# A change to a kernel

A Trainium2 kernel in Tile for eight cores. Each change is traced through the code before it is run; then its result is given, and at the end why.

## The inputs

From the reference program:

~~~python
D_MODEL = 1024
BATCH = 1
SEQ = 512
DEPTH = 1
N_META = 16
BLOCK_Q = 128
DIFF_HEADS = 8
DIFF_HEAD_DIM = 64
DIFF_V_DIM = 2 * DIFF_HEAD_DIM
DIFF_QK = DIFF_HEADS * 2 * DIFF_HEAD_DIM
DIFF_WIDTH = DIFF_HEADS * DIFF_V_DIM
SB_HEADS = 16
SB_HEAD_DIM = 64
SB_WIDTH = SB_HEADS * SB_HEAD_DIM
IN_SIZES = [DIFF_QK, DIFF_QK, DIFF_WIDTH, DIFF_WIDTH,
            SB_WIDTH, SB_WIDTH, SB_WIDTH, SB_WIDTH,
            D_MODEL, D_MODEL]
IN_OFFSETS = [int(v) for v in np.cumsum(IN_SIZES)[:-1]]
N_IN = int(sum(IN_SIZES))
DN_ALPHA = (2.0 * DEPTH) ** 0.25
DN_BETA = (8.0 * DEPTH) ** -0.25
LN_EPS = 1e-5
RMS_EPS = 1e-5
kernel_name = 'hybrid_diffattn_stickbreaking_gated_merge'
_drawn_inputs = setup_float32
def setup_float32(seed: int = 0) -> dict:
    key = jax.random.key(0)
    ks = jax.random.split(key, 14)
    f32 = jnp.float32
    x = jax.random.normal(ks[0], (BATCH, SEQ, D_MODEL), f32)
    meta_tokens = jax.random.normal(ks[1], (N_META, D_MODEL), f32)
    emb_ln_g = 1.0 + 0.02 * jax.random.normal(ks[2], (D_MODEL,), f32)
    emb_ln_b = 0.02 * jax.random.normal(ks[3], (D_MODEL,), f32)
    col_scale = np.concatenate([np.full((n,), DN_BETA if i in (2, 6) else 1.0, np.float32)
                                for i, n in enumerate(IN_SIZES)])
    w_in = jax.random.normal(ks[4], (DEPTH, D_MODEL, N_IN), f32) * (D_MODEL ** -0.5) * jnp.asarray(col_scale)
    b_gate = 0.01 * jax.random.normal(ks[5], (DEPTH, 2, D_MODEL), f32)
    diff_lambda = 0.1 * jax.random.normal(ks[6], (DEPTH, 4, DIFF_HEAD_DIM), f32)
    diff_subln_g = 1.0 + 0.02 * jax.random.normal(ks[7], (DEPTH, DIFF_V_DIM), f32)
    w_br_diff = jax.random.normal(ks[8], (DEPTH, DIFF_WIDTH, D_MODEL), f32) * (DIFF_WIDTH ** -0.5) * DN_BETA
    w_br_sb = jax.random.normal(ks[9], (DEPTH, SB_WIDTH, D_MODEL), f32) * (SB_WIDTH ** -0.5) * DN_BETA
    w_out = jax.random.normal(ks[10], (DEPTH, D_MODEL, D_MODEL), f32) * (D_MODEL ** -0.5) * DN_BETA
    ln_g = 1.0 + 0.02 * jax.random.normal(ks[11], (DEPTH, D_MODEL), f32)
    ln_b = 0.02 * jax.random.normal(ks[12], (DEPTH, D_MODEL), f32)
    return {'x': x, 'meta_tokens': meta_tokens, 'emb_ln_g': emb_ln_g, 'emb_ln_b': emb_ln_b,
            'w_in': w_in, 'b_gate': b_gate, 'diff_lambda': diff_lambda, 'diff_subln_g': diff_subln_g,
            'w_br_diff': w_br_diff, 'w_br_sb': w_br_sb, 'w_out': w_out, 'ln_g': ln_g, 'ln_b': ln_b}
def setup_float32(seed=0):
    import zlib
    import numpy as np
    out = dict(_drawn_inputs(seed))
    spreads = {}
    factors = {'meta_tokens': 4.293,
     'emb_ln_g': 2.765,
     'emb_ln_b': 2.734,
     'b_gate': 34.679,
     'diff_lambda': 5.519,
     'diff_subln_g': 34.807,
     'ln_g': 7.984,
     'ln_b': 8.168}
    for name, (base, spread) in spreads.items():
        noise = np.random.default_rng([zlib.crc32(name.encode()), seed]).standard_normal(out[name].shape)
        drawn = base * np.exp(spread * noise) if base else spread * noise
        out[name] = __import__('jax').numpy.asarray(drawn.astype(out[name].dtype))
    for name, factor in factors.items():
        out[name] = (out[name] * factor).astype(out[name].dtype)
    return out
def setup_inputs():
    return {k: jnp.asarray(v).astype(jnp.bfloat16) for k, v in setup_float32(0).items()}
~~~

## The kernel

This version passes the check below.

~~~python
import numpy as np
import ml_dtypes
from concourse import mybir, bass
from concourse.libnrt import PhysicalAddress
from concourse.replica_groups import get_dma_mask_from_physical, logical_to_physical_core_id
AF = mybir.ActivationFunctionType
ALU = mybir.AluOpType
bf = mybir.dt.bfloat16
f32 = mybir.dt.float32
f32r = mybir.dt.float32r
EPS = 1e-5
ALPHA = 2.0 ** 0.25
NEG = -1e30
GROUPS = [list(range(8))]
Q0 = [max(0, 128 * j - 16) for j in range(5)]
NC = [512 - q for q in Q0]
OFF = [0, 512, 912, 1184, 1328]
def input_shard_spec():
    return {}
def _consts():
    p = np.arange(128)
    ident = np.eye(128, dtype=np.float32)
    negtri = -(p[:, None] >= p[None, :]).astype(np.float32)
    c = np.arange(144)
    mask = np.where(p[:, None] < c[None, :], 0.0, NEG).astype(np.float32)
    grp = 0.125 * (p[:, None] // 8 == p[None, :] // 8).astype(np.float32)
    blob = np.concatenate([ident, negtri, mask, grp], axis=1).astype(ml_dtypes.bfloat16)
    same = (p[:, None] % 64 == p[None, :] % 64).astype(np.float32)
    sign = np.where(p < 64, 0.5, -0.5).astype(np.float32)
    fold = np.concatenate([0.5 * same, same * sign[:, None], ident], axis=1).astype(np.float32)
    slopes = 2.0 ** (-8.0 * np.arange(1, 9) / 8)
    alibi = (slopes[:, None] * np.arange(528)[None, :]).astype(np.float32)
    return blob, fold, alibi
def gather_route(node, to, frm):
    d = logical_to_physical_core_id(to, node, trn_type="TRN2")
    f = logical_to_physical_core_id(frm, node, trn_type="TRN2")
    return PhysicalAddress.from_phys(d), get_dma_mask_from_physical(f, d)
def kernel(tc, ins, outs):
    nc = tc.nc
    out = outs[0]
    x = ins["x"]
    pid = nc.partition_id()
    blob_h, fold_h, alibi_h = _consts()
    blob_d = nc.inline_tensor(blob_h, name="cblob")
    fold_d = nc.inline_tensor(fold_h, name="cfold")
    alibi_d = nc.inline_tensor(alibi_h, name="calibi")
    import contextlib
    es = contextlib.ExitStack()
    ET = mybir.EngineType
    with es:
        es.enter_context(nc.allow_non_contiguous_dma(reason="column blocks"))
        sb = es.enter_context(tc.sbuf_pool(name="sb", bufs=1))
        wk = es.enter_context(tc.sbuf_pool(name="wk", bufs=3))
        w2 = es.enter_context(tc.sbuf_pool(name="w2", bufs=2))
        sm = es.enter_context(tc.sbuf_pool(name="sm", bufs=8))
        pp = es.enter_context(tc.psum_pool(name="pp", bufs=8))
        def pt():
            return pp.tile([128, 512], f32, name="p")
        def ptb():
            return pp.tile([128, 1024], bf, name="p")
        xt = [sb.tile([128, 1024], bf, name=f"x{j}") for j in range(4)]
        x4 = sb.tile([128, 128], bf, name="x4")
        blob = sb.tile([128, 528], bf, name="blob")
        rows = sb.tile([16, 128], bf, name="rows")
        rows2 = sb.tile([3, 128], bf, name="rows2")
        nc.gpsimd.dma_start(out=xt[0][0:16, :], in_=ins["meta_tokens"][:, :])
        nc.sync.dma_start(out=xt[1][:, :], in_=x[0, 112:240, :])
        nc.scalar.dma_start(out=xt[0][16:128, :], in_=x[0, 0:112, :])
        nc.sync.dma_start(out=xt[2][:, :], in_=x[0, 240:368, :])
        nc.scalar.dma_start(out=xt[3][:, :], in_=x[0, 368:496, :])
        nc.sync.dma_start(out=x4[:], in_=x[0, 496:512, :].rearrange("r (k p) -> (r k) p", p=128))
        nc.gpsimd.dma_start(out=blob[:], in_=blob_d[:, :])
        nc.gpsimd.dma_start(out=rows[0:8, :], in_=ins["emb_ln_g"].rearrange("(k p) -> k p", p=128))
        nc.gpsimd.dma_start(out=rows[8:16, :], in_=ins["emb_ln_b"].rearrange("(k p) -> k p", p=128))
        ident = blob[:, 0:128]
        maskneg = blob[:, 256:400]
        wv_ = ins["w_in"][0].rearrange("(k p) (b c) -> p k b c", p=128, b=10)
        wblk = {}
        def load_w(b):
            t = sb.tile([128, 8, 128], bf, name=f"w{b}")
            nc.sync.dma_start(out=t[:], in_=wv_[:, :, b, bass.ds(pid * 128, 128)])
            wblk[b] = t
        load_w(4)
        load_w(5)
        load_w(0)
        load_w(1)
        wvt = sb.tile([128, 8, 2, 128], bf, name="wvt")
        nc.sync.dma_start(out=wvt[:, :, 1, :], in_=wv_[:, :, 6, bass.ds(pid * 128, 128)])
        nc.sync.dma_start(out=wvt[:, :, 0, :], in_=wv_[:, :, 2, bass.ds(pid * 128, 128)])
        nc.sync.dma_start(out=rows2[0:1, :], in_=ins["diff_subln_g"][:, :])
        nc.sync.dma_start(out=rows2[1:3, :], in_=ins["b_gate"][0, :, bass.ds(pid * 128, 128)])
        Bt = sb.tile([128, 528], f32, name="Bt")
        nc.sync.dma_start(out=Bt[:], in_=alibi_d[bass.ds(pid, 1), :].to_broadcast([128, 528]))
        lp = sb.tile([128, 4, 64], bf, name="lp")
        nc.sync.dma_start(out=lp[:], in_=ins["diff_lambda"][0:1].to_broadcast([128, 4, 64]))
        load_w(3)
        load_w(7)
        fold = sb.tile([128, 384], f32, name="fold")
        nc.sync.dma_start(out=fold[:], in_=fold_d[:, :])
        xr = sb.tile([128, 512], bf, name="xr")
        rowg = {}
        for nm in ("emb_ln_g", "emb_ln_b", "ln_g", "ln_b"):
            rowg[nm] = sb.tile([128, 512], bf, name="r" + nm)
        for h in range(2):
            hs = slice(64 * h, 64 * h + 64)
            cs = slice(512 * h, 512 * h + 512)
            nc.sync.dma_start(out=xr[hs, :], in_=x[0, bass.ds(pid * 64, 64), cs])
            for nm in rowg:
                v = ins[nm] if len(ins[nm].shape) == 1 else ins[nm][0]
                nc.sync.dma_start(out=rowg[nm][hs, :], in_=v[cs].partition_broadcast(64))
        load_w(8)
        load_w(9)
        wtail = {}
        for nm in ("w_br_sb", "w_br_diff", "w_out"):
            t = sb.tile([128, 8, 1024], bf, name="t" + nm)
            wtail[nm] = t
        def load_tail(nm):
            src = ins[nm][0].rearrange("(k p) c -> p k c", p=128)
            for hh in range(2):
                nc.sync.dma_start(out=wtail[nm][:, 4 * hh:4 * hh + 4, :], in_=src[:, 4 * hh:4 * hh + 4, :])
        load_tail("w_br_sb")
        load_tail("w_br_diff")
        load_tail("w_out")
        hT = sb.tile([128, 8, 528], bf, name="hT")
        mhalf = sb.tile([128, 1], f32, name="mhalf")
        m1 = sb.tile([128, 128], f32, name="m1")
        grp = sb.tile([128, 128], f32, name="grp")
        negtri = sb.tile([128, 128], f32r, name="negtri")
        negones = sb.tile([128, 128], f32r, name="negones")
        def rsqrt_pool(dst, src, n=128, neg=False):
            e = sm.tile([128, 1], f32, name="rsq")
            nc.gpsimd.tensor_scalar(e[:n], src, -1.0 if neg else 1.0, EPS, op0=ALU.mult, op1=ALU.add)
            nc.gpsimd.tensor_tensor(dst, e[:n], mhalf[:n], op=ALU.pow)
        warm = sb.tile([128, 512], bf, name="warm")
        nc.vector.memset(warm[:], 0.0)
        wact = sb.tile([128, 1], bf, name="wact")
        es.enter_context(tc.manual_schedule(engines={ET.DVE, ET.Activation, ET.Pool, ET.PE}))
        if True:
            nc.gpsimd.memset(mhalf[:], -0.5)
            nc.gpsimd.memset(m1[:], -1.0)
            nc.gpsimd.tensor_copy(negones[:], m1[:])
            nc.scalar.activation(wact[:], warm[:, 0:1], AF.Softplus)
            wp = pt()
            mean, rstd = {}, {}
            junk = sb.tile([128, 1024], bf, name="junk")
            def stats_dve(j, between=None):
                st = sm.tile([128, 2, 6], f32, name="st")
                nc.vector.bn_stats(st[:, 0, :], xt[j][:, 0:512])
                nc.vector.bn_stats(st[:, 1, :], xt[j][:, 512:1024])
                if between:
                    between()
                mv = sm.tile([128, 2], f32, name="mv")
                nc.vector.bn_aggr(mv[:], st[:].rearrange("p a b -> p (a b)"))
                mean[j] = mv[:, 0:1]
                rstd[j] = sm.tile([128, 1], f32, name="rs")
                rsqrt_pool(rstd[j][:], mv[:, 1:2])
            asum = {}
            def stats_act(j):
                asum[j] = sm.tile([128, 2], f32, name="as")
                nc.scalar.activation(junk[:], xt[j][:], AF.Identity, scale=1.0 / 1024, accum_out=asum[j][:, 0:1])
                nc.scalar.activation(junk[:], xt[j][:], AF.Square, scale=1.0 / 32, accum_out=asum[j][:, 1:2])
            def stats_fin(j):
                m2 = asum[j]
                nv = sm.tile([128, 1], f32, name="nv")
                nc.vector.scalar_tensor_tensor(nv[:], m2[:, 0:1], m2[:, 0:1], m2[:, 1:2], op0=ALU.mult, op1=ALU.subtract)
                mean[j] = m2[:, 0:1]
                rstd[j] = sm.tile([128, 1], f32, name="rs")
                rsqrt_pool(rstd[j][:], nv[:], neg=True)
            xh = {}
            def apply(j):
                xh[j] = sb.tile([128, 1024], bf, name=f"xh{j}")
                nc.vector.tensor_scalar(xh[j][:], xt[j][:], mean[j], rstd[j][:], op0=ALU.subtract, op1=ALU.mult)
            tp = {}
            BK = [(0, 0), (1, 0), (0, 1), (1, 1), (0, 2), (1, 2), (0, 3), (1, 3)]
            def warmup(n):
                for _ in range(n):
                    nc.tensor.matmul(wp[:], lhsT=warm[:, 0:128], rhs=warm[:], start=True, stop=True)
            def transp(j):
                g = j // 2
                if g not in tp:
                    tp[g] = (ptb(), ptb())
                for k in range(8):
                    b, o = BK[k]
                    o = 256 * o + 128 * (j % 2)
                    nc.tensor.transpose(tp[g][b][:, o:o + 128], xh[j][:, 128 * k:128 * k + 128], ident)
            def evac(g, k):
                b, o = BK[k]
                src = tp[g][b][:, 256 * o:256 * o + 256]
                dst = hT[:, k, 256 * g:256 * g + 256]
                if b == 1:
                    nc.scalar.activation(dst, src, AF.Identity, bias=cols[:, 8 + k:9 + k], scale=cols[:, k:k + 1])
                else:
                    nc.vector.tensor_scalar(dst, src, cols[:, k:k + 1], cols[:, 8 + k:9 + k], op0=ALU.mult, op1=ALU.add)
            warmup(14)
            stats_act(0)
            stats_dve(1)
            stats_act(3)
            stats_dve(2)
            apply(1)
            transp(1)
            warmup(3)
            stats_fin(0)
            nc.gpsimd.tensor_copy(grp[:], blob[:, 400:528])
            apply(2)
            transp(2)
            misc = ptb()
            rowp = misc[:, 0:16]
            nc.tensor.transpose(rowp, rows[:, :], ident[:16, :16])
            st4 = sm.tile([128, 6], f32, name="st4")
            mv4 = sm.tile([128, 2], f32, name="mv4")
            nc.vector.bn_stats(st4[:], x4[:])
            nc.vector.bn_aggr(mv4[:], st4[:])
            apply(0)
            transp(0)
            stats_fin(3)
            cols = sb.tile([128, 16], f32, name="cols")
            nc.vector.tensor_copy(cols[:], rowp)
            nc.vector.scalar_tensor_tensor(mv4[:, 1:2], mv4[:, 0:1], mv4[:, 0:1], mv4[:, 1:2], op0=ALU.mult, op1=ALU.add)
            ps4 = wp[:, 0:2]
            nc.tensor.matmul(ps4, lhsT=grp[:], rhs=mv4[:], start=True, stop=True)
            def projT(w, pieces, dst_ps, ks=range(8)):
                for (c0, c1, d) in pieces:
                    for k in ks:
                        nc.tensor.matmul(dst_ps[:, d:d + c1 - c0], lhsT=w[:, k, :], rhs=hT[:, k, c0:c1], start=(k == 0), stop=(k == 7))
            QF, KF, KC = (16, 528, 0), (0, 512, 0), (512, 528, 0)
            pq = pt()
            evac(0, 0)
            evac(0, 1)
            apply(3)
            for k in range(2, 8):
                evac(0, k)
            projT(wblk[4], [(16, 256, 0)], pq, range(4))
            transp(3)
            projT(wblk[4], [(16, 256, 0)], pq, range(4, 8))
            m4 = sm.tile([128, 2], f32, name="m4")
            nc.vector.tensor_copy(m4[:], ps4)
            nv4 = sm.tile([128, 1], f32, name="nv4")
            nc.vector.scalar_tensor_tensor(nv4[:], m4[:, 0:1], m4[:, 0:1], m4[:, 1:2], op0=ALU.mult, op1=ALU.subtract)
            rs4 = sm.tile([128, 1], f32, name="rs4")
            rsqrt_pool(rs4[:], nv4[:], neg=True)
            for k in range(6):
                evac(1, k)
            pk, pk2 = pt(), pt()
            projT(wblk[5], [(0, 256, 0)], pk)
            xh4 = sb.tile([128, 128], bf, name="xh4")
            nc.vector.tensor_scalar(xh4[:], x4[:], m4[:, 0:1], rs4[:], op0=ALU.subtract, op1=ALU.mult)
            for k in (6, 7):
                evac(1, k)
            tp4 = misc[:, 128:256]
            t4 = sb.tile([128, 16, 8], f32, name="t4")
            projT(wblk[4], [(256, 512, 240)], pq)
            nc.tensor.transpose(tp4, xh4[:], ident)
            nc.vector.tensor_tensor(t4[:], tp4.rearrange("p (r k) -> p r k", k=8), cols[:, 0:8].unsqueeze(1).to_broadcast([128, 16, 8]), op=ALU.mult)
            nc.vector.tensor_tensor(hT[:, :, 512:528].rearrange("p k r -> p r k"), t4[:], cols[:, 8:16].unsqueeze(1).to_broadcast([128, 16, 8]), op=ALU.add)
            projT(wblk[5], [(256, 512, 256)], pk)
            nc.gpsimd.tensor_copy(negtri[:], blob[:, 128:256])
            projT(wblk[4], [(512, 528, 496)], pq)
            projT(wblk[5], [KC], pk2)
        qd = sb.tile([128, 512], f32r, name="qd")
        kd = sb.tile([128, 528], f32r, name="kd")
        pqd = pt()
        projT(wblk[0], [QF], pqd)
        qs = sb.tile([128, 512], f32r, name="qs")
        ks = sb.tile([128, 640], f32r, name="ks")
        nc.gpsimd.tensor_scalar(ks[:, 528:640], m1[:, 0:112], 0.0, None, op0=ALU.mult)
        nc.vector.tensor_copy(ks[:, 0:512], pk[:])
        nc.scalar.activation(qs[:], pq[:], AF.Copy, scale=0.125)
        nc.vector.tensor_copy(ks[:, 512:528], pk2[:, 0:16])
        nc.gpsimd.affine_select(out=Bt[:, 384:528], in_=Bt[:, 384:528], pattern=[[-1, 144]],
                                compare_op=ALU.is_ge, fill=NEG, base=16, channel_multiplier=1)
        oa = [sb.tile([128, 8, 256], bf, name=f"oa{q}") for q in range(2)]
        for q in range(2):
            nc.gpsimd.memset(oa[q][:], 0.0)
        identr = sb.tile([128, 128], f32r, name="identr")
        nc.gpsimd.tensor_copy(identr[:], ident)
        nc.vector.tensor_scalar(qd[:], pqd[:], 0.125, None, op0=ALU.mult)
        zt = [[None, None] for _ in range(3)]
        def zcols(j, h, c0=0, c1=None):
            c1 = NC[j] if c1 is None else c1
            base = OFF[j] - OFF[2] if j >= 2 else 0
            return zt[min(j, 2)][h][:, base + c0:base + c1]
        spt = sb.tile([128, 2, 1344], f32r, name="spt")
        aT = sb.tile([128, 2, 1344], bf, name="aT")
        G = {3: spt[:, :, OFF[4]:OFF[4] + 16]}
        for j in (0, 1, 2):
            G[j] = sb.tile([128, 2, NC[j + 1]], f32r, name=f"G{j}")
        def sums(j):
            if j in (1, 2, 3):
                src = spt[:, :, OFF[j]:OFF[j] + NC[j]]
                nc.gpsimd.tensor_copy(G[j - 1][:, :, 0:128], src[:, :, 0:128])
                nc.vector.tensor_tensor(G[j - 1][:, :, 128:NC[j]], src[:, :, 128:NC[j]], G[j][:, :, :], op=ALU.add)
        SO, SN, JS = [0, 512, 912], [512, 400, 432], [(0,), (1,), (4, 3, 2)]
        for i in (2, 1, 0):
            zt[i] = [pt(), pt()]
            for j in JS[i]:
                for h in range(2):
                    hs = slice(64 * h, 64 * h + 64)
                    nc.tensor.matmul(zcols(j, h), lhsT=ks[hs, 128 * j:128 * j + 128], rhs=qs[hs, Q0[j]:512],
                                     start=(j in (0, 1, 4)), stop=False, skip_group_check=True)
            for j in JS[i]:
                for h in range(2):
                    m = maskneg[:, 16:144] if j == 0 else maskneg[:, 0:min(144, NC[j])]
                    nc.tensor.matmul(zcols(j, h, 0, m.shape[1]), lhsT=ident, rhs=m, start=False, stop=False, skip_group_check=True)
            for h in range(2):
                nc.scalar.activation(spt[:, h, SO[i]:SO[i] + SN[i]], zt[i][h][:, 0:SN[i]], AF.Softplus)
            for j in JS[i]:
                sums(j)
        pk = pt()
        projT(wblk[1], [KF], pk)
        nc.vector.tensor_copy(kd[:, 0:512], pk[:])
        pk2 = pt()
        projT(wblk[1], [KC], pk2)
        nc.vector.tensor_copy(kd[:, 512:528], pk2[:, 0:16])
        def prefix(i):
            for j in JS[i]:
                for h in range(2):
                    nc.tensor.matmul(zcols(j, h), lhsT=negtri[:], rhs=spt[:, h, OFF[j]:OFF[j] + NC[j]],
                                     start=False, stop=(j == 4), skip_group_check=True)
            for j in JS[i]:
                if j < 4:
                    for h in range(2):
                        nc.tensor.matmul(zcols(j, h, 128 if j else 112), lhsT=negones[:], rhs=G[j][:, h, :],
                                         start=False, stop=True, skip_group_check=True)
            for h in range(2):
                nc.scalar.activation(aT[:, h, SO[i]:SO[i] + SN[i]], zt[i][h][:, 0:SN[i]], AF.Exp)
        vt = sb.tile([128, 5, 256], bf, name="vt")
        vd, vs = vt[:, :, 0:128], vt[:, :, 128:256]
        def values(j, eng):
            p = pt()
            for k in range(8):
                nc.tensor.matmul(p[:, 0:256], lhsT=hT[:, k, 128 * j:128 * j + 128], rhs=wvt[:, k, :, :].rearrange("p a b -> p (a b)"),
                                 start=(k == 0), stop=(k == 7))
            if eng is nc.scalar:
                nc.scalar.copy(vt[:, j, :], p[:, 0:256])
            else:
                nc.vector.tensor_copy(vt[:, j, :], p[:, 0:256])
        def values_last():
            p = pt()
            for a_ in range(2):
                for k in range(8):
                    nc.tensor.matmul(p[:, 16 * a_:16 * a_ + 16], lhsT=wvt[:, k, a_, :], rhs=hT[:, k, 512:528], start=(k == 0), stop=(k == 7))
            v4 = sb.tile([128, 32], bf, name="v4")
            nc.vector.tensor_copy(v4[:], p[:, 0:32])
            return v4
        def values_last2(v4):
            p = ptb()
            for a_ in range(2):
                nc.tensor.transpose(p[:16, 128 * a_:128 * a_ + 128], v4[:, 16 * a_:16 * a_ + 16], ident)
            nc.tensor.transpose(p[:, 256:259], rows2[:, :], ident[:3, :3])
            nc.vector.tensor_copy(vt[:16, 4, :], p[:16, 0:256])
            nc.vector.tensor_scalar(sg4[:], p[:, 256:257], 0.4, None, op0=ALU.mult)
            nc.vector.tensor_scalar(hb[:], p[:, 257:259], 0.5, None, op0=ALU.mult)
        ex = {nm: sb.tile([128, 8, 64], bf, name="x" + nm) for nm in ("ys", "md", "ms", "yd")}
        cc = es.enter_context(tc.collective(replica_groups=GROUPS, shared_outs=[t[:] for t in ex.values()] + [t[:] for t in oa], sems=8))
        sem = dict(zip(list(ex) + [(0, 0), (0, 1), (1, 0), (1, 1)], cc.sems))
        inc = {}
        def send(nm, src):
            inc[nm] = cc.remote_dma_broadcast_einops(ex[nm][:], src[:].rearrange("p (s f) -> p s f", s=8), remote_sem=sem[nm], rearrange="R p S f -> S p R f")
        def recv(nm):
            cc.wait_inc(sem[nm], inc[nm], acquire=[ex[nm][:]])
        def fold_stats(src):
            st = sm.tile([128, 6], f32, name="fst")
            nc.vector.bn_stats(st[:], src)
            mv = sm.tile([128, 2], f32, name="fmv")
            nc.vector.bn_aggr(mv[:], st[:])
            return mv
        def fold_rows(mv):
            ps = pt()
            nc.tensor.matmul(ps[:, 0:2], lhsT=fold[:, 0:128], rhs=mv[:], start=True, stop=True)
            nc.tensor.matmul(ps[:, 2:3], lhsT=fold[:, 128:256], rhs=mv[:, 0:1], start=True, stop=True)
            md = sm.tile([128, 3], f32, name="fmd")
            nc.vector.tensor_copy(md[:], ps[:, 0:3])
            vv = sm.tile([128, 1], f32, name="fvv")
            nc.vector.scalar_tensor_tensor(vv[:], md[:, 2:3], md[:, 2:3], md[:, 1:2], op0=ALU.mult, op1=ALU.add)
            rs = sm.tile([128, 1], f32, name="frs")
            rsqrt_pool(rs[:], vv[:])
            return md, rs
        Sx, Ex, nmx, Px, ssx, dgx, ATx, yx, rrx = ({} for _ in range(9))
        def S_mm(i):
            L = 144 + 128 * i
            qsl = slice(128 * i, 128 * i + 128)
            lo = max(0, L - 512)
            S0 = [pt(), pt()] if lo else None
            S = [pt(), pt()]
            if lo:
                for c in range(2):
                    nc.tensor.matmul(S0[c][:, 0:16], lhsT=qd[64 * c:64 * c + 64, qsl], rhs=kd[64 * c:64 * c + 64, 0:lo], start=True, stop=True)
            for c in range(2):
                nc.tensor.matmul(S[c][:, 0:L - lo], lhsT=qd[64 * c:64 * c + 64, qsl], rhs=kd[64 * c:64 * c + 64, lo:L], start=True, stop=True)
            for c in range(2):
                E = w2.tile([128, 528], f32, name=f"E{c}")
                nm = sm.tile([128, 1], f32, name="nm")
                init = 3.0e38
                if lo:
                    nm0 = sm.tile([128, 1], f32, name="nm0")
                    nc.vector.tensor_tensor_reduce(out=E[:, 0:lo], in0=S0[c][:, 0:16], in1=Bt[:, 528 - L:528 - L + lo], scale=-1.0, scalar=init,
                                                   op0=ALU.add, op1=ALU.min, accum_out=nm0[:])
                    init = nm0[:]
                nc.vector.tensor_tensor_reduce(out=E[:, lo:L], in0=S[c][:, 0:L - lo], in1=Bt[:, 528 - L + lo:528], scale=-1.0, scalar=init,
                                               op0=ALU.add, op1=ALU.min, accum_out=nm[:])
                Px[i, c] = wk.tile([128, 528], bf, name=f"P{c}")
                ssx[i, c] = sm.tile([128, 1], f32, name="ss")
                nc.scalar.activation(Px[i, c][:, 0:L], E[:, 0:L], AF.Exp, bias=nm[:], scale=-1.0, accum_out=ssx[i, c][:])
        def dg(i):
            for c in range(2):
                r = sm.tile([128, 1], f32, name="r")
                nc.vector.reciprocal(r[:], ssx[i, c][:])
                dgx[i, c] = wk.tile([128, 128], bf, name=f"dg{c}")
                if c == 0:
                    nc.vector.tensor_scalar(dgx[i, c][:], ident, r[:], None, op0=ALU.mult)
                else:
                    nc.gpsimd.tensor_scalar(dgx[i, c][:], ident, r[:], nlam[:], op0=ALU.mult, op1=ALU.mult)
        def C(i):
            nt = i + 2
            ATx[i] = AT = w2.tile([128, 640], bf, name="AT")
            at = pt()
            yx[i] = y = pt()
            for j in range(nt):
                n = 128 if j < nt - 1 else 16
                o = at[:n, 128 * j:128 * j + 128] if j < nt - 1 else y[:n, 128:256]
                for c in range(2):
                    nc.tensor.matmul(o, lhsT=Px[i, c][:, 128 * j:128 * j + n], rhs=dgx[i, c][:], start=(c == 0), stop=(c == 1))
            w = 128 * (nt - 1)
            if i in (3, 1):
                nc.scalar.copy(AT[:, 0:w], at[:, 0:w])
                nc.vector.tensor_copy(AT[:16, w:w + 128], y[:16, 128:256])
            else:
                nc.vector.tensor_copy(AT[:, 0:w], at[:, 0:w])
                nc.scalar.copy(AT[:16, w:w + 128], y[:16, 128:256])
        def AV(i):
            nt = i + 2
            y = yx[i]
            for j in range(nt):
                n = 128 if j < nt - 1 else 16
                nc.tensor.matmul(y[:, 0:128], lhsT=ATx[i][:n, 128 * j:128 * j + 128], rhs=vd[:n, j, :], start=(j == 0), stop=(j == nt - 1))
            jk = w2.tile([128, 128], bf, name="jk")
            ssq = sm.tile([128, 1], f32, name="ssq")
            nc.scalar.activation(jk[:], y[:, 0:128], AF.Square, scale=128.0 ** -0.5, accum_out=ssq[:])
            rrx[i] = sm.tile([128, 1], f32, name="rr")
            rsqrt_pool(rrx[i][:], ssq[:])
        YdT = sb.tile([128, 512], bf, name="YdT")
        def yn_(i):
            rrx[i, "yn"] = yn = wk.tile([128, 128], bf, name="yn")
            nc.vector.tensor_scalar(yn[:], yx[i][:, 0:128], rrx[i][:], None, op0=ALU.mult)
        def T(i):
            qsl = slice(128 * i, 128 * i + 128)
            yn = rrx[i, "yn"]
            yt = ptb()
            nc.tensor.transpose(yt[:, 0:128], yn[:], ident)
            nc.vector.scalar_tensor_tensor(YdT[:, qsl], yt[:, 0:128], sg4[:], g2d[:, qsl], op0=ALU.mult, op1=ALU.mult)
        def tanh_of(b, bias=None):
            p = pt()
            projT(wblk[b], [QF], p)
            th = w2.tile([128, 512], f32, name="th")
            if bias is None:
                nc.scalar.activation(th[:], p[:], AF.Tanh, scale=0.5)
            else:
                nc.scalar.activation(th[:], p[:], AF.Tanh, bias=bias, scale=0.5)
            return p, th
        sgm = {}
        def m_gate(t_, b):
            return t_, tanh_of(b, bias=hb[:, t_:t_ + 1])[1]
        def m_send(g, nm):
            t_, th = g
            sgm[nm] = sb.tile([128, 512], bf, name=f"sg{t_}")
            nc.vector.tensor_scalar(sgm[nm][:], th[:], 0.5, 0.5, op0=ALU.mult, op1=ALU.add)
            send(nm, sgm[nm])
        lpp = sb.tile([128, 2, 64], f32, name="lpp")
        lps = sb.tile([128, 2], f32, name="lps")
        sg4 = sb.tile([128, 1], f32, name="sg4")
        hb = sb.tile([128, 2], f32, name="hb")
        lpe = sb.tile([128, 2], f32, name="lpe")
        nlam = sb.tile([128, 1], f32, name="nlam")
        hr = w2.tile([128, 512], f32, name="th")
        hrr = sb.tile([128, 512], f32r, name="hrr")
        mvr = fold_stats(xr[:])
        prefix(2)
        nc.vector.tensor_tensor(lpp[:, 0, :], lp[:, 0, :], lp[:, 1, :], op=ALU.mult)
        nc.vector.tensor_tensor(lpp[:, 1, :], lp[:, 2, :], lp[:, 3, :], op=ALU.mult)
        nc.vector.reduce_sum(lps[:], lpp[:], axis=mybir.AxisListType.X)
        prefix(1)
        prefix(0)
        md, rs = fold_rows(mvr)
        nc.scalar.activation(lpe[:], lps[:], AF.Exp)
        nc.vector.scalar_tensor_tensor(hr[:], xr[:], md[:, 0:1], rowg["emb_ln_g"][:], op0=ALU.subtract, op1=ALU.mult)
        nc.vector.scalar_tensor_tensor(hr[:], hr[:], rs[:], rowg["emb_ln_b"][:], op0=ALU.mult, op1=ALU.add)
        values(0, nc.scalar)
        v4 = values_last()
        S_mm(3)
        values(1, nc.scalar)
        nc.vector.tensor_scalar(hrr[:], hr[:], ALPHA, None, op0=ALU.mult)
        nc.vector.tensor_tensor(nlam[:], lpe[:, 1:2], lpe[:, 0:1], op=ALU.subtract)
        nc.vector.tensor_scalar(nlam[:], nlam[:], -0.2, None, op0=ALU.add)
        S_mm(2)
        values(2, nc.scalar)
        values_last2(v4)
        dg(3)
        values(3, nc.vector)
        dg(2)
        pgd, thd = tanh_of(3)
        C(3)
        C(2)
        S_mm(1)
        yp = pt()
        for j in range(5):
            n = 128 if j < 4 else 16
            for h in range(2):
                nc.tensor.matmul(yp[64 * h:64 * h + 64, Q0[j]:512], lhsT=vs[:n, j, 64 * h:64 * h + 64],
                                 rhs=aT[:n, h, OFF[j]:OFF[j] + NC[j]], start=(j == 0), stop=(j == 4), skip_group_check=True)
        AV(3)
        AV(2)
        S_mm(0)
        g2d = sb.tile([128, 512], bf, name="g2d")
        yn_(3)
        nc.vector.scalar_tensor_tensor(g2d[:], thd[:], 1.0, pgd[:], op0=ALU.add, op1=ALU.mult)
        yn_(2)
        pgs, ths = tanh_of(7)
        dg(1)
        dg(0)
        T(3)
        T(2)
        C(1)
        C(0)
        g2s = sb.tile([128, 512], bf, name="g2s")
        nc.vector.scalar_tensor_tensor(g2s[:], ths[:], 1.0, pgs[:], op0=ALU.add, op1=ALU.mult)
        YsT = sb.tile([128, 512], bf, name="YsT")
        nc.vector.scalar_tensor_tensor(YsT[:], yp[:], 0.5, g2s[:], op0=ALU.mult, op1=ALU.mult)
        send("ys", YsT)
        gmd = m_gate(0, 8)
        AV(1)
        AV(0)
        yn_(1)
        yn_(0)
        m_send(gmd, "md")
        gms = m_gate(1, 9)
        T(1)
        T(0)
        send("yd", YdT)
        epst = sb.tile([128, 1], f32, name="epst")
        nc.gpsimd.memset(epst[:], EPS)
        nc.scalar.activation(wact[:], epst[:], AF.Sqrt)
        m_send(gms, "ms")
        po = [pt(), pt()]
        for q in range(2):
            nc.tensor.matmul(po[q][:, 0:256], lhsT=identr[:], rhs=hrr[:, 256 * q:256 * q + 256], start=True, stop=False, skip_group_check=True)
        def branch(w, YA, half):
            p = pt()
            for cb in range(4):
                for R in range(8):
                    nc.tensor.matmul(p[:, 64 * cb:64 * cb + 64], lhsT=w[:, R, 512 * half + 128 * cb:512 * half + 128 * cb + 128], rhs=YA[:, R, :],
                                     start=(R == 0), stop=(R == 7))
            return p[:, 0:256]
        recv("ys")
        recv("md")
        recv("ms")
        ms = sb.tile([128, 2, 256], bf, name="ms")
        def branch_s(half):
            p = branch(wtail["w_br_sb"], ex["ys"], half)
            nc.vector.tensor_tensor(ms[:, half, :], p, ex["ms"][:, 4 * half:4 * half + 4, :].rearrange("p a b -> p (a b)"), op=ALU.mult)
        branch_s(0)
        branch_s(1)
        recv("yd")
        mg = sb.tile([128, 8, 64], bf, name="mg")
        mdm = sb.tile([128, 2, 256], bf, name="mdm")
        for half in range(2):
            p = branch(wtail["w_br_diff"], ex["yd"], half)
            nc.vector.tensor_tensor(mdm[:, half, :], p, ex["md"][:, 4 * half:4 * half + 4, :].rearrange("p a b -> p (a b)"), op=ALU.mult)
            nc.vector.tensor_tensor(mg[:, 4 * half:4 * half + 4, :].rearrange("p a b -> p (a b)"), mdm[:, half, :], ms[:, half, :], op=ALU.add)
        sto = sm.tile([128, 2, 6], f32, name="sto")
        for q, ks_ in ((0, (0, 1, 2, 3)), (1, (0, 1, 2, 3)), (0, (4, 5, 6, 7)), (1, (4, 5, 6, 7))):
            for k in ks_:
                for h in range(2):
                    nc.tensor.matmul(po[q][64 * h:64 * h + 64, 0:256], lhsT=mg[:, k, :],
                                     rhs=wtail["w_out"][:, k, 512 * h + 256 * q:512 * h + 256 * q + 256],
                                     start=False, stop=(k == 7), skip_group_check=True)
            if ks_[-1] == 7:
                nc.vector.bn_stats(sto[:, q, :], po[q][:, 0:256])
        mvo = sm.tile([128, 2], f32, name="fmv")
        nc.vector.bn_aggr(mvo[:], sto[:].rearrange("p a b -> p (a b)"))
        pso = pt()
        nc.tensor.matmul(pso[:, 0:2], lhsT=fold[:, 0:128], rhs=mvo[:], start=True, stop=True)
        nc.tensor.matmul(pso[:, 2:3], lhsT=fold[:, 128:256], rhs=mvo[:, 0:1], start=True, stop=True)
        mdo = sm.tile([128, 3], f32, name="fmd")
        nc.vector.tensor_copy(mdo[:], pso[:, 0:3])
        vvo = sm.tile([128, 1], f32, name="fvv")
        nc.vector.scalar_tensor_tensor(vvo[:], mdo[:, 2:3], mdo[:, 2:3], mdo[:, 1:2], op0=ALU.mult, op1=ALU.add)
        sdo = sm.tile([128, 1], f32, name="frs")
        nc.scalar.activation(sdo[:], vvo[:], AF.Sqrt, bias=epst[:])
        rso = sm.tile([128, 1], f32, name="rso")
        zg = w2.tile([128, 512], f32, name="th")
        for q in range(2):
            cs = slice(256 * q, 256 * q + 256)
            nc.vector.scalar_tensor_tensor(zg[:, cs], po[q][:, 0:256], mdo[:, 0:1], rowg["ln_g"][:, cs], op0=ALU.subtract, op1=ALU.mult)
        nc.vector.reciprocal(rso[:], sdo[:])
        ob = [sb.tile([128, 256], bf, name=f"ob{q}") for q in range(2)]
        for q in range(2):
            cs = slice(256 * q, 256 * q + 256)
            nc.vector.scalar_tensor_tensor(ob[q][:], zg[:, cs], rso[:], rowg["ln_b"][:, cs], op0=ALU.mult, op1=ALU.add)
        for arm in tc.SwitchCoreId([ET.Pool], n=512):
            r = arm.logical % 8
            dst, mask = gather_route(arm.node_id_4, arm.logical - r, arm.logical)
            n = sum(bin(gather_route(arm.node_id_4, arm.logical - r, arm.logical - r + q)[1]).count("1") for q in range(8))
            for q in range(2):
                for h in range(2):
                    hs = slice(64 * h, 64 * h + 64)
                    cc.remote_dma(oa[q][hs, r, :], ob[q][hs, :], remote_sem=sem[q, h], pid=dst.pnc, routing_id=dst.rid, dma_engine_mask=mask)
            if r == 0:
                for q in range(2):
                    for h in range(2):
                        cc.wait_inc(sem[q, h], n, acquire=[oa[q][64 * h:64 * h + 64]])
        ov = out[0].rearrange("(R r) (h q c) -> h q r R c", r=64, h=2, q=2)
        for q in range(2):
            for h in range(2):
                (nc.sync if h == 0 else nc.scalar).dma_start(out=ov[h, q], in_=oa[q][64 * h:64 * h + 64])
~~~

## The check

Each version is built for the chip and then run in the instruction-level simulator with its race detector on. The run must end, and the outputs must be finite and agree with the reference within bounds. A version can fail by a data race, a semaphore race, a deadlock, NaN or inf, wrong values, a read of memory that it has not written, or a refusal by the build. The simulator fills memory that was never written with NaN and refuses most reads of bytes that still belong to an earlier tile. Tile gives a tile its slot at its first write; tiles of one tag take their slots in the order in which the code first writes them, while other ready work may be reordered; a deadlock over slots is found when the kernel is built.

## Change 1, to the kernel above

~~~diff
--- before.py
+++ after.py
@@ -27,7 +27,7 @@
     blob = np.concatenate([ident, negtri, mask, grp], axis=1).astype(ml_dtypes.bfloat16)
     same = (p[:, None] % 64 == p[None, :] % 64).astype(np.float32)
     sign = np.where(p < 64, 0.5, -0.5).astype(np.float32)
-    fold = np.concatenate([0.5 * same, same * sign[:, None], ident], axis=1).astype(np.float32)
+    fold = np.concatenate([0.5 * same, same * sign[:, None]], axis=1).astype(np.float32)
     slopes = 2.0 ** (-8.0 * np.arange(1, 9) / 8)
     alibi = (slopes[:, None] * np.arange(528)[None, :]).astype(np.float32)
     return blob, fold, alibi
@@ -91,24 +91,25 @@
         nc.sync.dma_start(out=rows2[1:3, :], in_=ins["b_gate"][0, :, bass.ds(pid * 128, 128)])
         Bt = sb.tile([128, 528], f32, name="Bt")
         nc.sync.dma_start(out=Bt[:], in_=alibi_d[bass.ds(pid, 1), :].to_broadcast([128, 528]))
+        load_w(3)
+        xr = sb.tile([128, 512], bf, name="xr")
+        rowg = {}
+        def load_row(nm):
+            v = ins[nm] if len(ins[nm].shape) == 1 else ins[nm][0]
+            rowg[nm] = sb.tile([128, 512], bf, name="r" + nm)
+            nc.sync.dma_start(out=rowg[nm][:], in_=v.rearrange("(h c) -> h c", h=2).unsqueeze(1).to_broadcast([2, 64, 512]))
+        for h in range(2):
+            nc.sync.dma_start(out=xr[64 * h:64 * h + 64, :], in_=x[0, bass.ds(pid * 64, 64), 512 * h:512 * h + 512])
         lp = sb.tile([128, 4, 64], bf, name="lp")
         nc.sync.dma_start(out=lp[:], in_=ins["diff_lambda"][0:1].to_broadcast([128, 4, 64]))
-        load_w(3)
         load_w(7)
-        fold = sb.tile([128, 384], f32, name="fold")
+        fold = sb.tile([128, 256], f32, name="fold")
         nc.sync.dma_start(out=fold[:], in_=fold_d[:, :])
-        xr = sb.tile([128, 512], bf, name="xr")
-        rowg = {}
-        for nm in ("emb_ln_g", "emb_ln_b", "ln_g", "ln_b"):
-            rowg[nm] = sb.tile([128, 512], bf, name="r" + nm)
-        for h in range(2):
-            hs = slice(64 * h, 64 * h + 64)
-            cs = slice(512 * h, 512 * h + 512)
-            nc.sync.dma_start(out=xr[hs, :], in_=x[0, bass.ds(pid * 64, 64), cs])
-            for nm in rowg:
-                v = ins[nm] if len(ins[nm].shape) == 1 else ins[nm][0]
-                nc.sync.dma_start(out=rowg[nm][hs, :], in_=v[cs].partition_broadcast(64))
+        load_row("emb_ln_g")
+        load_row("emb_ln_b")
         load_w(8)
+        load_row("ln_g")
+        load_row("ln_b")
         load_w(9)
         wtail = {}
         for nm in ("w_br_sb", "w_br_diff", "w_out"):
@@ -191,75 +192,82 @@
                     nc.scalar.activation(dst, src, AF.Identity, bias=cols[:, 8 + k:9 + k], scale=cols[:, k:k + 1])
                 else:
                     nc.vector.tensor_scalar(dst, src, cols[:, k:k + 1], cols[:, 8 + k:9 + k], op0=ALU.mult, op1=ALU.add)
-            warmup(14)
-            stats_act(0)
-            stats_dve(1)
-            stats_act(3)
-            stats_dve(2)
-            apply(1)
-            transp(1)
-            warmup(3)
-            stats_fin(0)
-            nc.gpsimd.tensor_copy(grp[:], blob[:, 400:528])
-            apply(2)
-            transp(2)
-            misc = ptb()
-            rowp = misc[:, 0:16]
-            nc.tensor.transpose(rowp, rows[:, :], ident[:16, :16])
-            st4 = sm.tile([128, 6], f32, name="st4")
-            mv4 = sm.tile([128, 2], f32, name="mv4")
-            nc.vector.bn_stats(st4[:], x4[:])
-            nc.vector.bn_aggr(mv4[:], st4[:])
-            apply(0)
-            transp(0)
-            stats_fin(3)
-            cols = sb.tile([128, 16], f32, name="cols")
-            nc.vector.tensor_copy(cols[:], rowp)
-            nc.vector.scalar_tensor_tensor(mv4[:, 1:2], mv4[:, 0:1], mv4[:, 0:1], mv4[:, 1:2], op0=ALU.mult, op1=ALU.add)
-            ps4 = wp[:, 0:2]
-            nc.tensor.matmul(ps4, lhsT=grp[:], rhs=mv4[:], start=True, stop=True)
             def projT(w, pieces, dst_ps, ks=range(8)):
                 for (c0, c1, d) in pieces:
                     for k in ks:
                         nc.tensor.matmul(dst_ps[:, d:d + c1 - c0], lhsT=w[:, k, :], rhs=hT[:, k, c0:c1], start=(k == 0), stop=(k == 7))
             QF, KF, KC = (16, 528, 0), (0, 512, 0), (512, 528, 0)
-            pq = pt()
-            evac(0, 0)
-            evac(0, 1)
+            QA, KA = [(16, 256, 0)], [(0, 256, 0)]
+            cols = sb.tile([128, 16], f32, name="cols")
+            warmup(14)
+            stats_act(2)
+            stats_dve(1)
+            stats_dve(0)
+            apply(1)
+            st3 = sm.tile([128, 2, 6], f32, name="st")
+            nc.vector.bn_stats(st3[:, 0, :], xt[3][:, 0:512])
+            transp(1)
+            misc = ptb()
+            rowp = misc[:, 0:16]
+            nc.tensor.transpose(rowp, rows[:, :], ident[:16, :16])
+            apply(0)
+            warmup(2)
+            transp(0)
+            stats_fin(2)
+            nc.vector.bn_stats(st3[:, 1, :], xt[3][:, 512:1024])
+            mv3 = sm.tile([128, 2], f32, name="mv")
+            nc.vector.bn_aggr(mv3[:], st3[:].rearrange("p a b -> p (a b)"))
+            mean[3] = mv3[:, 0:1]
+            rstd[3] = sm.tile([128, 1], f32, name="rs")
+            rsqrt_pool(rstd[3][:], mv3[:, 1:2])
+            nc.gpsimd.tensor_copy(grp[:], blob[:, 400:528])
+            nc.vector.tensor_copy(cols[:], rowp)
+            pq, pk = pt(), pt()
+            for k in range(8):
+                evac(0, k)
+            projT(wblk[4], QA, pq)
+            apply(2)
             apply(3)
-            for k in range(2, 8):
-                evac(0, k)
-            projT(wblk[4], [(16, 256, 0)], pq, range(4))
+            projT(wblk[5], KA, pk, range(5))
+            transp(2)
             transp(3)
-            projT(wblk[4], [(16, 256, 0)], pq, range(4, 8))
+            projT(wblk[5], KA, pk, range(5, 8))
+            st4 = sm.tile([128, 6], f32, name="st4")
+            mv4 = sm.tile([128, 2], f32, name="mv4")
+            nc.vector.bn_stats(st4[:], x4[:])
+            nc.vector.bn_aggr(mv4[:], st4[:])
+            nc.vector.scalar_tensor_tensor(mv4[:, 1:2], mv4[:, 0:1], mv4[:, 0:1], mv4[:, 1:2], op0=ALU.mult, op1=ALU.add)
+            pqd = pt()
+            projT(wblk[0], QA, pqd)
+            pk2 = pt()
+            ps4 = pk2[:, 64:66]
+            nc.tensor.matmul(ps4, lhsT=grp[:], rhs=mv4[:], start=True, stop=True)
+            for k in range(6):
+                evac(1, k)
+            projT(wblk[4], [(256, 512, 240)], pq)
             m4 = sm.tile([128, 2], f32, name="m4")
             nc.vector.tensor_copy(m4[:], ps4)
             nv4 = sm.tile([128, 1], f32, name="nv4")
             nc.vector.scalar_tensor_tensor(nv4[:], m4[:, 0:1], m4[:, 0:1], m4[:, 1:2], op0=ALU.mult, op1=ALU.subtract)
             rs4 = sm.tile([128, 1], f32, name="rs4")
             rsqrt_pool(rs4[:], nv4[:], neg=True)
-            for k in range(6):
+            nc.gpsimd.tensor_copy(negtri[:], blob[:, 128:256])
+            for k in (6, 7):
                 evac(1, k)
-            pk, pk2 = pt(), pt()
-            projT(wblk[5], [(0, 256, 0)], pk)
             xh4 = sb.tile([128, 128], bf, name="xh4")
             nc.vector.tensor_scalar(xh4[:], x4[:], m4[:, 0:1], rs4[:], op0=ALU.subtract, op1=ALU.mult)
-            for k in (6, 7):
-                evac(1, k)
             tp4 = misc[:, 128:256]
             t4 = sb.tile([128, 16, 8], f32, name="t4")
-            projT(wblk[4], [(256, 512, 240)], pq)
+            projT(wblk[5], [(256, 512, 256)], pk, range(4))
             nc.tensor.transpose(tp4, xh4[:], ident)
+            projT(wblk[5], [(256, 512, 256)], pk, range(4, 8))
             nc.vector.tensor_tensor(t4[:], tp4.rearrange("p (r k) -> p r k", k=8), cols[:, 0:8].unsqueeze(1).to_broadcast([128, 16, 8]), op=ALU.mult)
             nc.vector.tensor_tensor(hT[:, :, 512:528].rearrange("p k r -> p r k"), t4[:], cols[:, 8:16].unsqueeze(1).to_broadcast([128, 16, 8]), op=ALU.add)
-            projT(wblk[5], [(256, 512, 256)], pk)
-            nc.gpsimd.tensor_copy(negtri[:], blob[:, 128:256])
+            projT(wblk[5], [KC], pk2)
             projT(wblk[4], [(512, 528, 496)], pq)
-            projT(wblk[5], [KC], pk2)
+            projT(wblk[0], [(256, 528, 240)], pqd)
         qd = sb.tile([128, 512], f32r, name="qd")
         kd = sb.tile([128, 528], f32r, name="kd")
-        pqd = pt()
-        projT(wblk[0], [QF], pqd)
         qs = sb.tile([128, 512], f32r, name="qs")
         ks = sb.tile([128, 640], f32r, name="ks")
         nc.gpsimd.tensor_scalar(ks[:, 528:640], m1[:, 0:112], 0.0, None, op0=ALU.mult)
@@ -406,7 +414,9 @@
                 r = sm.tile([128, 1], f32, name="r")
                 nc.vector.reciprocal(r[:], ssx[i, c][:])
                 dgx[i, c] = wk.tile([128, 128], bf, name=f"dg{c}")
-                if c == 0:
+                if c == 1 and i < 2:
+                    nc.vector.tensor_scalar(dgx[i, c][:], ident, r[:], nlam[:], op0=ALU.mult, op1=ALU.mult)
+                elif c == 0:
                     nc.vector.tensor_scalar(dgx[i, c][:], ident, r[:], None, op0=ALU.mult)
                 else:
                     nc.gpsimd.tensor_scalar(dgx[i, c][:], ident, r[:], nlam[:], op0=ALU.mult, op1=ALU.mult)
@@ -511,12 +521,12 @@
         AV(2)
         S_mm(0)
         g2d = sb.tile([128, 512], bf, name="g2d")
+        dg(1)
         yn_(3)
-        nc.vector.scalar_tensor_tensor(g2d[:], thd[:], 1.0, pgd[:], op0=ALU.add, op1=ALU.mult)
+        dg(0)
         yn_(2)
         pgs, ths = tanh_of(7)
-        dg(1)
-        dg(0)
+        nc.vector.scalar_tensor_tensor(g2d[:], thd[:], 1.0, pgd[:], op0=ALU.add, op1=ALU.mult)
         T(3)
         T(2)
         C(1)
~~~

### Trace

**1. Hunks, in order.**
- `_consts`: `fold` loses its third block, `ident`, so it goes from [128, 384] to [128, 256] f32.
- Loads: `fold` tile narrows. `xr`, `lp` and `load_w(3)` move. The `rowg` rows go from two 64-partition loads each to one load through `load_row`, with source `[2, 64, 512]` and destination `[128, 512]`.
- Front block: statistics move (tile 2 on ACT, tile 3 on DVE). Transposes, evacuations and projections are interleaved anew. `ps4` moves from `wp` to `pk2[:, 64:66]`, and `pqd` is first written earlier. PSUM tag `p` (8 slots) and `sm` tags `st`, `mv`, `rs`, `nv`, `as` are touched.
- `dg`: for `i < 2`, c = 1 moves from Pool to DVE.
- Late order: `dg(1)`, `dg(0)` come earlier; `g2d` comes after `tanh_of(7)`.

**2. `fold`.** Does anything read columns 256:384? The reads are `fold[:, 0:128]` and `fold[:, 128:256]`, in `fold_rows` and in the `pso` matmuls. `identr` is copied from `ident = blob[:, 0:128]`. Nothing reads the lost block, and tile and DRAM constant both have 256 columns.

**3. `load_row`.** The source is `v.rearrange("(h c) -> h c", h=2).unsqueeze(1).to_broadcast([2, 64, 512])`, steps 512, 0, 1.
- Walked flat, element (h, r, c) pairs with destination partition 64h + r, column c. Partition 0 gets v[0:512], partition 63 the same, partitions 64 and 127 get v[512:1024]. That equals the old pair of loads.
- The repeated element is in the source, and the Trainium skill on DMA allows a source to repeat; the destination names each element once. The destination steps partitions in dim 0 only.
- An outer source dimension of 2 limits the engines used (k = 2), which costs time only.
- Are ranks 2 and 3 accepted together by `dma_start`? The element counts agree (65,536), but no other plain load in the kernel pairs different ranks, and the Trainium skill does not say. This stays a small open risk of refusal.
- All four names are loaded before `hr`, `zg` and `ob` read them. `xr` is still two [64, 512] loads.

**4. Statistics.** Each tile needs one mean and one rstd before `apply`.
- Tiles 1 and 0: `stats_dve`. Tile 2: `stats_act(2)` then `stats_fin(2)`, where `nv` is mean² − E[x²] and `neg=True` restores the sign.
- Tile 3: `st3[:, 0, :]`, later `st3[:, 1, :]`, then `bn_aggr`, `mean[3]`, `rsqrt_pool(rstd[3][:], mv3[:, 1:2])`. Both halves are written before the aggregate.
- Slots: `st` has 3 tiles, `mv` 3, `rs` 4, and `rsq` 5 in the front block, all within 8. `apply(2)` and `apply(3)` come after their sources.

**5. `cols`.** It is now made before `warmup(14)`, and `evac` reads it by closure. Writer: `nc.vector.tensor_copy(cols[:], rowp)`, after the transpose of `rows` into `misc[:, 0:16]` on PE. The first reader is `evac(0, 0)`, later. No read of unwritten bytes.

**6. PSUM slots.** First writes in order: `wp` (1), `tp[0]` (2, 3), `misc` (4), `pq` (5), `pk` (6), `tp[1]` (7, 8), `pqd` (9), `pk2` (10).
- Can `pqd` get a slot? The last access of `wp` is now `warmup(2)`, because `ps4` no longer lives there. So `wp` is free before `pqd`'s first matmul.
- `pk2` needs another: the two `tp[0]` tiles end at `evac(0, 7)`, which needs `transp(1)`, `transp(0)` and `cols` only. PE has already required all eight `evac(0, k)` in `projT(wblk[4], QA, pq)`. Granted.
- Next, `zt[2]` takes two: `tp[0]`'s remaining tile and a `tp[1]` tile. `zt[1]` and `zt[0]` take the rest of `tp[1]`, `misc` and two of those of `pq`, `pk`, `pqd`, `pk2`, freed by the `qs`, `ks` and `qd` copies. Those copies stand before the `zt` matmuls and `sums` in the code and need no `zt` tile. No cycle.

**7. Queue cycles in the front block.** PE needs, in turn: `xh[1]`, `rows`, `xh[0]`, `hT` of group 0, `xh[2]`, `xh[3]`, `mv4`, group 1 of `hT`, `xh4`, `hT[:, :, 512:528]`.
- DVE supplies them: `apply(1)`, `apply(0)`, `cols`, even `evac(0)`, `apply(2)`, `apply(3)`, `mv4`, `evac(1)` for k = 0, 2, 4, then `m4`, `evac(1, 6)`, `xh4`, `t4`.
- Does `m4` wait on PE work that itself waits on `evac(1, 6)`? `ps4`'s matmul precedes `projT(wblk[4], [(256, 512, 240)], pq)`, and so waits on nothing of group 1. `rsqrt_pool(rs4...)` follows `grp` on Pool, with no wait on later PE work.
- `xh4` comes after `evac(1, 6)`, and PE's transpose `tp4` comes after it. Closed.

**8. Accumulation groups.** The Trainium skill on PSUM says `first_mm` clears bits over the bank and leaves data.
- `pk`: k = 0..4, then k = 5..7, with transposes into `tp[1]` between: other banks. The second piece starts after the first stopped; its own split (0..3, 4..7) has a transpose into `misc` between.
- `pq`: columns 0:240, 240:496, 496:512, each complete before the next.
- `pqd`: 0:240, then `(256, 528, 240)` covers 240:512. The total is 512 and one bank.
- `pk2`: `ps4` is a start-and-stop matmul at columns 64:66; `KC` later writes 0:16 with a new start. Only the bits of the finished group go. `m4` reads those columns, and Tile orders same-bank pairs of two engines, so DVE's read and PE's `KC` do not collide.
- `KC`, `(512, 528, 496)` and `(256, 528, 240)` follow the write of `hT[:, :, 512:528]`, so no NaN is read.

**9. Bank sharing in `evac`.** `BK` sends even k to bank 0 (DVE) and odd k to bank 1 (ACT), so each engine has its own bank; the transposes of `transp(3)` into bank 0 finish before `evac(1, 0)` by data dependency and Tile's same-bank ordering.

**10. `dg` on DVE.** `nc.vector.tensor_scalar(dgx[i, c][:], ident, r[:], nlam[:], ...)`: both pointer scalars are f32, so they share a dtype, as the Trainium skill on the Vector engine demands of two scalars. All operands are SBUF starting at partition 0. `nlam` is finished before `S_mm(2)`.
- Tag `dg{c}` has 3 slots: tiles for i = 3, 2, 1, then 0. The fourth takes `dg(3)`'s slot, last read by `C(3)`, earlier in PE order. `ssx[1, c]` and `ssx[0, c]` come from `S_mm(1)` and `S_mm(0)`, both earlier. No wait runs back to DVE.

**11. `g2d` after `tanh_of(7)`.** `th` has 2 slots: `hr`, `thd`, then `ths`. Does `ths` wait on `thd`, still unread? It takes `hr`'s slot, released by `hrr` long before. The next `th` tile (`m_gate(0, 8)`) needs `thd`'s, released by `g2d`, which now precedes `T(3)`.
- PSUM: when `pgs` is first written, `pgd`, `yp` and at most two `y` tiles must be live; the `S_mm(1)` and `S_mm(0)` banks go with their reductions, which precede on DVE. There is room, and `g2d` does not need `pgs` in any case. From `T(3)` on, live tiles are as they were.
- `T(3)` and `T(2)` read `g2d` after its write.

**12. Weighing.** Reordering, slots, groups and operands all close. The riskiest new PSUM access is `ps4` in `pk2`, closed by its complete start-and-stop group and by `m4`'s same-bank ordering before `KC`. What remains is the rank mismatch of `load_row`, which would be a refusal by the build if the builder compares shapes; its element order is right. The forecast is that the version passes.

Verdict before the run: it passes the check (chance of passing: 85 in 100).

### Result

The version read memory that it had not written, or went out of bounds.

~~~text
concourse.bass_interp.WorkerFailure: Worker process crashed during simulation: 1 (exit code 1), 2 (exit code 1), 3 (exit code 1), 4 (exit code 1), 5 (exit code 1), 6 (exit code 1), 8 (exit code 1)
Worker 1 raised RuntimeError: Attempt to read data for sbuf tensor hT_180 (id: 34) accessed memory that's uninitialized
(The other workers' errors are in this exception's `raised`, and on stderr.)
~~~

## Why change 1 failed

Another version passed the same check. Against the failing version:

~~~diff
--- before.py
+++ after.py
@@ -244,7 +244,6 @@
             nc.tensor.matmul(ps4, lhsT=grp[:], rhs=mv4[:], start=True, stop=True)
             for k in range(6):
                 evac(1, k)
-            projT(wblk[4], [(256, 512, 240)], pq)
             m4 = sm.tile([128, 2], f32, name="m4")
             nc.vector.tensor_copy(m4[:], ps4)
             nv4 = sm.tile([128, 1], f32, name="nv4")
@@ -254,6 +253,7 @@
             nc.gpsimd.tensor_copy(negtri[:], blob[:, 128:256])
             for k in (6, 7):
                 evac(1, k)
+            projT(wblk[4], [(256, 512, 240)], pq)
             xh4 = sb.tile([128, 128], bf, name="xh4")
             nc.vector.tensor_scalar(xh4[:], x4[:], m4[:, 0:1], rs4[:], op0=ALU.subtract, op1=ALU.mult)
             tp4 = misc[:, 128:256]
~~~

In the failing version `projT(wblk[4], [(256, 512, 240)], pq)` is written right after `for k in range(6): evac(1, k)`, while `for k in (6, 7): evac(1, k)` comes later. `projT` loops `ks=range(8)`, so its last two matmuls take `rhs=hT[:, k, 256:512]` for k = 6 and 7. `evac(1, 6)` and `evac(1, 7)` are the only writers of those columns: `dst = hT[:, k, 256 * g:256 * g + 256]` with g = 1. Dependencies are recorded from accesses in code order, so a read traced before its writer gets no wait on it; the later write becomes a write that must follow the read. The k = 6 matmul therefore meets bytes nothing has written, and the message names `hT_180` as uninitialized. That k = 6 is the first such read follows from the loop; the message names only the tensor.

The repair removes the call from that place and puts it after `for k in (6, 7)`, so all eight slices are written first. That is a cure. The deciding rule comes from the code and the language's dependency tracking.

On a chip nothing would order the write before the read either: the products would use leftover SBUF bytes, giving wrong queries (not run).

The trace in hindsight. Step 7 went wrong. It listed what PE needs as "group 1 of `hT`" in one piece, and quoted `projT(wblk[4], [(256, 512, 240)], pq)` only to say that the `ps4` matmul precedes it "and so waits on nothing of group 1". It looked for a cycle and assumed that the projection waits for `evac(1, 6)` and `evac(1, 7)`. The diff prints the call above `for k in (6, 7):`, and `ks=range(8)` against `for k in range(6)` shows two slices read before they are written. The passing kernel had the call below both loops. Step 8 checked columns and k ranges for the accumulation groups, but for NaN only `hT[:, :, 512:528]`, not the k slices of columns 256:512. Step 12's "Reordering, slots, groups and operands all close" rests on step 7 and is false of the reordering.

Step 7's DVE list also places `m4` before `evac(1, 6)` correctly, but that order settles nothing about the read. Step 3's worry over the shapes of `load_row` is answered: the passing version keeps that line.

To carry over. When a reordering splits a producer loop, compare the index range written so far with the full range of each consumer now placed between the parts; a tracker that follows code order gives no wait on a writer that comes later.
